# A change to a kernel

A Trainium2 kernel in raw Bass. Each change is traced through the code before it is run; then its result is given, and at the end why.

## The inputs

From the reference program:

~~~python
D_MODEL = 1024
BATCH = 1
SEQ = 512
DEPTH = 1
HEAD_DIM = 64
D_MIX = D_MODEL
D_CONV = D_MIX // 2
D_ATTN = D_MIX - D_CONV
N_HEADS = D_ATTN // HEAD_DIM
CONV_WIDTH = 3
DILATED_BRANCHES = ((128, 1), (512, 4), (2048, 16))
BLOCK = 128
D_FF = ((-(-8 * D_MODEL // 3) + 255) // 256) * 256
D_IN = 3 * D_CONV + 3 * D_ATTN
EPS = 1e-6
SSM_WIDTH = D_MODEL // 2
SSM_GROUP = 16
SSM_GROUPS = SSM_WIDTH // SSM_GROUP
SSM_STATE = 64
SSM_CHUNK_MAX = 512
DT_MIN = 1e-3
DT_MAX = 1e-1
ATTN_HEADS = 8
ATTN_WIDTH = ATTN_HEADS * HEAD_DIM
IDX_HEADS = 8
IDX_DIM = 64
IDX_SCALE = (IDX_HEADS * IDX_DIM) ** -0.5
TOPK_MAX = 256
Q_BLOCK = 128
RMS_EPS = 1e-6
IN_WIDTHS = (
    SSM_WIDTH,
    SSM_WIDTH,
    ATTN_WIDTH,
    HEAD_DIM,
    HEAD_DIM,
    ATTN_WIDTH,
    IDX_HEADS * IDX_DIM,
    IDX_DIM,
    IDX_HEADS,
    D_MODEL,
    D_MODEL,
)
IN_COLS = sum(IN_WIDTHS)
IN_SPLITS = tuple(int(s) for s in np.cumsum(IN_WIDTHS)[:-1])
_drawn_inputs = setup_inputs
def setup_inputs(seed=0):
    out = dict(first_inputs(seed))
    for name, value in second_inputs(seed + 1).items():
        if name != "x":
            out[name + "_2"] = value
    return out
def setup_inputs(seed=0):
    import zlib
    import numpy as np
    out = dict(_drawn_inputs(seed))
    spreads = {}
    factors = {'norm_g_2': 8.0,
     'b_mod_2': 8.0,
     'a_re_2': 64.0,
     'a_im_2': 64.0,
     'b_re_2': 64.0,
     'b_im_2': 64.0,
     'c_re_2': 64.0,
     'c_im_2': 64.0,
     'log_dt_2': 64.0,
     'b_glu_2': 57.596}
    for name, (base, spread) in spreads.items():
        noise = np.random.default_rng([zlib.crc32(name.encode()), seed]).standard_normal(out[name].shape)
        drawn = base * np.exp(spread * noise) if base else spread * noise
        out[name] = __import__('jax').numpy.asarray(drawn.astype(out[name].dtype))
    for name, factor in factors.items():
        out[name] = (out[name] * factor).astype(out[name].dtype)
    return out
~~~

## The kernel

This version passes the check below. Parts that the changes do not touch are left out, as marked.

~~~python
import concourse.bass as bass
from concourse import mybir
from contextlib import ExitStack
import numpy as np
F32 = mybir.dt.float32
F32R = mybir.dt.float32r
I32 = mybir.dt.int32
ALU = mybir.AluOpType
ACT = mybir.ActivationFunctionType
AX = mybir.AxisListType
P = 128
S = 512
TB = S // P
D = 1024
KD = D // P
HALF = D // 2
KH = HALF // P
HD = 64
NPAIR = 4
FF = ((-(-8 * D // 3) + 255) // 256) * 256
KF = FF // P
EPS = 1e-6
# ... lines 23 to 26 left out
IDX_SCALE = float((8 * 64) ** -0.5)
G2, NST, GP = 32, 64, 16
NCH = G2 * NST // P
LEVELS = 9
MIX_STEPS, S5_STEPS = 9, 32
Z_U, Z_GB, Z_GC, Z_Q, Z_K, Z_V = (j * HALF for j in range(6))
Y_XA, Y_ZA, Y_Q, Y_K, Y_ZB, Y_QI, Y_KI, Y_WI = 0, 512, 1024, 1536, 1664, 2176, 2688, 2752
Y_GA, Y_GB = 2760, 3784
NKI = Y_GA - Y_KI
N_MIX = 0
N_WO = N_MIX + 24
N_FF = N_WO + KD
N_DN = N_FF + 2 * KF
N_KV = N_DN + KF
N_IX = N_KV + 2
N_S5 = N_IX + 2 * NPAIR
N_AT = N_S5 + 24
# ... lines 44 to 50 stand in the diff
V_GMIX, V_CONV, V_GCONV, V_GATT, V_GFFN, V_C, V_NG, V_BMOD, V_BGLU, V_DSK, V_FG, V_GQ, V_GK = \
    0, 8, 20, 24, 28, 36, 44, 52, 76, 84, 88, 96, 97
NV1 = 98
W_ARE, W_AIM, W_LDT = 0, 16, 32
# ... lines 55 to 65 left out
def gfree_count(n):
    return n // 2 - (KF // 2 if n >= N_KV else 0)
class Steps:
    def __init__(self, eng, sem):
        self.eng, self.sem, self.base, self.k, self.i, self.per = eng, sem, 0, 0, None, 0
    def mark(self, ins):
        ins.then_inc(self.sem, 1)
        self.k += 1
        return self.k
    def need(self, k=None):
        k = self.k if k is None else k
        self.eng.wait_ge(self.sem, self.base + k if self.i is None else self.i * self.per + (self.base + k))
# ... lines 78 to 82 left out
def program(nc, io):
# ... lines 84 to 88 left out
    with ExitStack() as ctx:
        base = (nc.sbuf_base + 63) // 64 * 64
        top = [base]
        def at(name, shape, dt=F32, off=None):
            size = 4 * int(np.prod(shape[1:]))
            if off is None:
                off = top[0]
                top[0] += (size + 31) // 32 * 32
            return nc.alloc_sbuf_tensor_at(name, shape, dt, offset=off)
        def sem(name):
            return ctx.enter_context(nc.semaphore(name))
        PB = [ctx.enter_context(nc.psum_tensor(f"bank{b}", [P, S], F32)) for b in range(8)]
        SB, TBANK, OB = (PB[4], PB[5], PB[6], PB[2]), (PB[6], PB[2], PB[4], PB[5]), PB[7]
        AB = ((PB[0], PB[3]), (PB[1], PB[2]))
        xT = at("xT", [P, KD, S])
# ... lines 104 to 108 left out
        vec, svec = at("vec", [P, NV1]), at("svec", [P, NV2])
        ones = at("ones", [P, P])
        epst = at("epst", [P, 1])
        csil, mod, gs = at("csil", [P, KD]), at("mod", [P, 3 * KD]), at("gs", [P, KD])
        mx, nmx, rs, rinv = (at(n, [P, 8]) for n in ("mx", "nmx", "rs", "rinv"))
        sm = at("sm", [P, 24])
# ... lines 115 to 128 left out
        macc = at("macc", [P, 3 * D], F32, A0 + 65536)
        mraw = [at(f"mraw{s}", [P, D], F32, A0 + 77824 + 4096 * s) for s in range(2)]
        ssc, ssa = at("ssc", [P, S], F32, A0 + 86016), at("ssa", [P, S], F32, A0 + 88064)
        rc, ra = at("rc", [P, S], F32, A0), at("ra", [P, S], F32, A0 + 2048)
        nt1, nt2 = at("nt1", [P, S], F32, A0 + 4096), at("nt2", [P, S], F32, A0 + 6144)
# ... lines 134 to 139 left out
        bdg = at("bdg", [P, 2, NCH, 2 * GP], F32, S0 + 2048)
        bbT = at("bbT", [P, 2, KH, P], F32, S0 + 6144)
        craw = at("craw", [P, 2, KH, NST], F32, S0 + 10240)
        cTt = at("cTt", [P, 2, NCH, 2 * GP], F32, S0 + 12288)
# ... lines 144 to 146 left out
        out_tok = at("out_tok", [P, TB, D], F32, A0)
        B0 = A0 + 90112
        L = at("L", [P, 2, CB[4]], F32, B0)
        pT = at("pT", [P, 2, CB[4]], F32, B0 + 10240)
        qn, kn = at("qn", [P, S], F32, B0 + 20480), at("kn", [P, S], F32, B0 + 22528)
        vtok = at("vtok", [P, TB, P], F32, B0 + 24576)
        score, work = at("score", [P, CB[4]], F32, B0 + 26624), at("work", [P, CB[4]], F32, B0 + 31744)
        relu_b = [at(f"relu{s}", [P, S], F32, B0 + 36864 + 2048 * s) for s in range(2)]
        ybL = at("ybL", [P, KH, S], F32R, B0 + 31744)
# ... lines 156 to 161 stand in the diff
        qx = [at("qx0", [P, S], F32R, B0 + 20480), at("qx1", [P, S], F32R, B0 + 12288)]
        kx, kxL = at("kx", [P, S], F32R, B0 + 14336), at("kxL", [P, S], F32R, B0 + 16384)
        eb = at("eb", [P, 2, 2, S], F32, B0)
        et = [at(f"et{j}", [P, 2, S // 2], F32, B0 + 8192 + 2048 * j) for j in range(4)]
        bbS, dgS = at("bbS", [P, 2, P], F32, B0 + 24576), at("dgS", [P, P], F32, B0 + 25600)
        cpS = at("cpS", [P, 4, 2, P], F32, B0 + 36864)
        thg = at("thg", [P, S], F32, B0 + 24576)
        yg = at("yg", [P, S], F32, B0 + 40960)
        t1, t2, t3, t4, gr, gi, hr0, hr1, hi0, hi1 = (
            at(n, [P, S], F32, B0 + 2048 * j) for j, n in
            enumerate(("t1", "t2", "t3", "t4", "gr", "gi", "hr0", "hr1", "hi0", "hi1")))
        kvraw, kiraw = at("kvraw", [P, S], F32, B0), at("kiraw", [P, S], F32, B0 + 2048)
        xaS = at("xaS", [P, S], F32, B0 + 20480)
        mask1 = at("mask1", [P, S], F32, B0 + 40960)
        pw = at("pw", [P, 2, LEVELS, NCH], F32, B0 + 43008)
        vt2 = at("vt2", [P, TB, HD], F32, B0 + 43008)
        wtok = at("wtok", [P, TB, 8], F32, B0 + 44032)
        assert B0 + 44160 <= nc.sbuf_usable_end
        x_in = [sem(f"x_in{t}") for t in range(TB)]
        cst_in, mask_in, glu_full, vec_in, vecp_in, svec_in, s5_in, out_done = (
            sem(n) for n in ("cst_in", "mask_in", "glu_full", "vec_in", "vecp_in", "svec_in", "s5_in", "out_done"))
        w_full = [sem(f"w_full{s}") for s in range(2)]
        hi_done, lo_done = sem("hi_done"), sem("lo_done")
        slot_used = sem("slot_used")
        gfree = [sem(f"gfree{s}") for s in range(2)]
        m_full = [sem(f"m_full{s}") for s in range(2)]
        m_used = sem("m_used")
        vstep, astep, pstep = sem("vstep"), sem("astep"), sem("pstep")
        pe_pre, vec_cp, init_v, init_p = (sem(n) for n in ("pe_pre", "vec_cp", "init_v", "init_p"))
        r0d, xt_mm, xt_done, sq0_rdy, sq0_used, h1f, h1h, h1_done, vec_rdy, s5_cv = (
            sem(n) for n in ("r0d", "xt_mm", "xt_done", "sq0_rdy", "sq0_used", "h1f", "h1h", "h1_done", "vec_rdy",
                             "s5_cv"))
        ss_mm, ss_rd, rs_rdy, qn_rdy = (sem(n) for n in ("ss_mm", "ss_rd", "rs_rdy", "qn_rdy"))
        q_hi, q_lo, qx_hi, kx_hi = (sem(n) for n in ("q_hi", "q_lo", "qx_hi", "kx_hi"))
        vtr, vt_done, ych = sem("vtr"), sem("vt_done"), sem("ych")
        sc_ready, sc_free, nm, ex, pn = (sem(n) for n in ("sc_ready", "sc_free", "nm", "ex", "pn"))
        tr_mm, t_free, pv, o_free, yo_rdy = (sem(n) for n in ("tr_mm", "t_free", "pv", "o_free", "yo_rdy"))
        ssum, ssm, rr, nt_done = (sem(n) for n in ("ssum", "ssm", "rr", "nt_done"))
        x1_rdy, x1h, x1l = sem("x1_rdy"), sem("x1h"), sem("x1l")
        sg_rdy, a32_rdy, ah_rdy, a_done, dn_done = (sem(n) for n in ("sg_rdy", "a32_rdy", "ah_rdy", "a_done", "dn_done"))
# ... lines 202 to 208 stand in the diff
        kv_tr, kv_ev, ix_ready, relu_rdy, r_used = (sem(n) for n in ("kv_tr", "kv_ev", "ix_ready", "relu_rdy", "r_used"))
        xa_rdy, bu_done, bu_free, h_rdy, y_mm, y_free, yg_rdy, ya_h, ya_done = (
            sem(n) for n in ("xa_rdy", "bu_done", "bu_free", "h_rdy", "y_mm", "y_free", "yg_rdy", "ya_h", "ya_done"))
        e_full = [sem(f"e_full{s}") for s in range(2)]
        e_used = sem("e_used")
        th_rdy, y2h, y2_done, ybh, yb_done = (
            sem(n) for n in ("th_rdy", "y2h", "y2_done", "ybh", "yb_done"))
        mg_rdy, mgh, mg_done = sem("mg_rdy"), sem("mgh"), sem("mg_done")
        x3_rdy, xf_rdy, xf_tr, ot_done, r_fin = (sem(n) for n in ("x3_rdy", "xf_rdy", "xf_tr", "ot_done", "r_fin"))
        fin = [sem(f"fin{t}") for t in range(TB)]
        def wait(eng, s, v):
            if not (isinstance(v, int) and v <= 0):
                eng.wait_ge(s, v)
        class Slot:
            def __init__(self, first, j=0, per=0, i=0):
                c = first + j
                self.par = c % 2
                self.n = c + per * i if isinstance(i, int) else i * per + c
                self.half = c // 2 + per // 2 * i if isinstance(i, int) else i * (per // 2) + c // 2
                self.gf = self.half - (KF // 2 if c >= N_KV else 0)
            def next(self, k=2):
                s = Slot(0)
                s.par, s.n, s.half, s.gf = self.par, self.n + k, self.half + k // 2, self.gf + k // 2
                return s
# ... lines 233 to 240 left out
        def _(sp_):
# ... lines 242 to 246 left out
            def load(s, src, width=P, shape=KD):
                wait(sp_, lo_done, s.n - 1)
# ... lines 249 to 289 left out
            def at_(i, last):
                s = Slot(N_AT + 1, 0, 2, i)
                wait(sp_, lo_done, s.n - 1)
# ... lines 293 to 312 left out
        def _(pool):
# ... lines 314 to 324 left out
            with pool.Fori(0, NPAIR) as i:
                for m in range(6):
                    pool.wait_ge(m_used, i * 6 + (m + 2))
                    pool.dma_start(mraw[m % 2][:], w_mod_2[0][bass.ds(i * (2 * P) + (m // 3) * P, P),
                                                             (m % 3) * D:(m % 3 + 1) * D]).then_inc(m_full[m % 2], 16)
# ... lines 330 to 356 left out
            pool.wait_ge(slot_used, N_DN + KF)
# ... lines 358 to 398 left out
        def _(pe):
            mm = nc.tensor.matmul
            def transposes(dst, srcs, idn=ident):
                for t, src in enumerate(srcs):
                    m, kk = src.shape[1], src.shape[0]
                    ins = nc.tensor.transpose(dst[0:m, t * P:t * P + kk], src, idn[0:kk, 0:kk])
                return ins
            def products(s, terms):
                pe.wait_ge(lo_done, s.n + 1)
                for k, rh, rl, o, a, z in terms:
                    mm(o, blk(wH[s.par], k), rh, start=a, stop=False)
                    mm(o, blk(wH[s.par], k), rl, start=False, stop=False)
                    ins = mm(o, blk(wL[s.par], k), rh, start=False, stop=z)
                if z:
                    ins.then_inc(slot_used, 1)
            def project(s, m=P, each=None):
                wait(pe, gfree[s.par], s.gf)
                pe.wait_ge(lo_done, s.n + 1)
                o = PB[s.par][0:m, :]
                for k in range(KD):
                    a, b = wH[s.par][:, k * P:k * P + m], wL[s.par][:, k * P:k * P + m]
                    if each is not None:
                        pe.wait_ge(each, k + 1)
                    mm(o, a, hH[:, k, :], start=(k == 0), stop=False)
                    mm(o, a, hL[:, k, :], start=False, stop=False)
                    ins = mm(o, b, hH[:, k, :], start=False, stop=(k == KD - 1))
                ins.then_inc(slot_used, 1)
# ... lines 426 to 442 left out
            def blkc(b):
                return slice(b * P, (b + 1) * P)
            def attend(a, v, vcol):
# ... lines 446 to 451 left out
                wait(pe, o_free, a + 1)
                for hh in range(2):
                    r = slice(HD * hh, HD * hh + HD)
                    pe.wait_ge(t_free, a * 8 + (4 * hh + 4 + 4))
                    for kb in range(TB):
                        ins = mm(OB[r, P * kb:S], v[:, kb, vcol(hh)], pT[:, hh, OFF[kb]:OFF[kb + 1]],
                                 start=(kb == 0), stop=(kb == TB - 1), skip_group_check=True)
                    ins.then_inc(pv, 1)
            for s in (y_mm, y_mm, ix_ready, xf_tr):
                pe.nop().then_inc(s, 1)
# ... lines 462 to 465 left out
            for t in range(TB):
                pe.wait_ge(x_in[t], 16)
                for k in range(KD):
                    if t == 0 and k == KD - 1:
                        pe.wait_ge(vec_cp, 1)
                    ins = transposes(PB[k][:, t * P:(t + 1) * P], [x_tok[:, t, k * P:(k + 1) * P]])
                    if t == TB - 1:
                        ins.then_inc(xt_mm, 1)
            for k in range(KD):
                pe.wait_ge(sq0_rdy, k + 1)
                mm(PB[0][:], ones[:], (sqx, a32)[k % 2][:], start=(k == 0), stop=(k == KD - 1),
                   skip_group_check=True).then_inc(sq0_used, 1)
# ... lines 478 to 484 left out
            def head_sums(a, ks):
                freed(pe, ks)
                pe.wait_ge(sc_free, a * 8 + 4)
                for e, sq in enumerate((sqq, sqk)):
                    mm(SB[e][:], bdones, sq[:], start=True, stop=True).then_inc(ss_mm, 1)
            def mix(i, last):
# ... lines 491 to 493 left out
                transposes(PB[3], [vT[:, blkc(b)] for b in range(TB)]).then_inc(vtr, 1)
# ... lines 495 to 507 left out
            def out_half(sl, half, k0=0, k1=KH):
                pe.wait_ge(lo_done, sl.n + 1)
                o = PB[sl.par + 2 * half]
                for k in range(k0, k1):
# ... lines 512 to 514 left out
                    mm(o[:], blk(wH[sl.par], f), mixH[:, f, :], start=a, stop=False)
                    mm(o[:], blk(wH[sl.par], f), mixL[:, f, :], start=False, stop=False)
                    ins = mm(o[:], blk(wL[sl.par], f), mixH[:, f, :], start=False, stop=z)
                if half and z:
                    ins.then_inc(slot_used, 1)
            project(Slot(0), each=h1_done)
            project(Slot(1))
            project(Slot(2))
            freed(pe, Slot(0, 2))
            head_sums(0, Slot(1))
            with pe.Fori(0, NPAIR - 1) as i:
                mix(i, False)
            mix(NPAIR - 1, True)
            for s in range(2):
                out_half(Slot(N_WO, s), 1, 0, KH - 1)
            pe.wait_ge(ssum, 1)
            mm(PB[4][:], ones[:], ssc[:], start=True, stop=True).then_inc(ssm, 1)
# ... lines 532 to 537 stand in the diff
                    pe.wait_ge(gfree[s], sl.gf)
                    out_half(sl, 0)
                    out_half(sl, 1)
            project(Slot(N_FF), each=x1l)
# ... lines 542 to 555 stand in the diff
                for s in range(2):
                    sl = Slot(N_DN, s, 2, i)
                    pe.wait_ge(lo_done, sl.n + 1)
                    kf = i * 2 + s
                    rh, rl = (t[:, bass.ds(kf, 1), :].rearrange("p k t -> p (k t)") if not isinstance(i, int)
                              else t[:, kf, :] for t in (aH, aL))
                    if first:
                        pe.wait_ge(a_done, kf + 1)
                    for d in (range(KD) if not first or s else (2, 3, 4, 5, 6, 7, 0, 1)):
                        a, z = first and s == 0, last and s == 1
                        if a and d == 0:
                            pe.wait_ge(a_done, KF)
                        if a and d == 6:
                            pe.wait_ge(mod_cp, 1)
                        mm(PB[d][:], blk(wH[s], d), rh, start=a, stop=False, skip_group_check=True)
                        mm(PB[d][:], blk(wH[s], d), rl, start=False, stop=False, skip_group_check=True)
                        ins = mm(PB[d][:], blk(wL[s], d), rh, start=False, stop=z, skip_group_check=True)
                        if z and d < KD - 1:
                            ins.then_inc(dn_done, 1)
                    ins.then_inc(slot_used, 1)
            down(0, True, False)
# ... lines 577 to 591 stand in the diff
                           ).then_inc(s5_tr, 1)
            freed(pe, Slot(N_KV, 0))
            transposes(PB[3], [kvraw[:, blkc(b)] for b in range(TB)]).then_inc(kv_tr, 1)
            freed(pe, Slot(N_KV, 1))
            transposes(PB[2], [kiraw[0:NKI, blkc(b)] for b in range(TB)]).then_inc(kv_tr, 1)
            with pe.Fori(0, NPAIR) as i:
                project(Slot(N_IX, 0, 2, i))
                project(Slot(N_IX, 1, 2, i))
# ... lines 600 to 612 left out
            def y_out(j, c):
# ... lines 614 to 617 left out
                for e, h in enumerate(((hr0, hr1)[c % 2], (hi0, hi1)[c % 2])):
                    ins = mm(OB[:], cpS[:, c, e, :], h[:], start=False, stop=(c == 3 and e == 1), skip_group_check=True)
                ins.then_inc(y_mm, 1)
            def b_in(j, c):
# ... lines 622 to 626 left out
                for e in range(2):
                    ins = mm((SB if c % 2 == 0 else TBANK)[e][:], bbS[r, e, :], xaS[r, :], start=True, stop=True)
                ins.then_inc(bu_done, 1)
# ... lines 630 to 689 left out
            def to_tokens(i):
                for s in range(2):
                    pe.wait_ge(xf_rdy, i * 2 + (s + 1))
                    wait(pe, ot_done, i * 2 + 1)
                    transposes(TBANK[s], [(t3, t4)[s][:, blkc(b)] for b in range(TB)]).then_inc(xf_tr, 1)
# ... lines 695 to 702 left out
            for t in range(TB):
                ins = mm(PB[4][:, t:t + 1], gr[:, blkc(t)], ones[:, 0:1], start=True, stop=True)
            ins.then_inc(ssm, 1)
        @block.scalar
        def _(act):
            A = nc.scalar.activation
            def copy(o, i_, scale=1.0):
                return A(o, i_, ACT.Copy, scale=scale)
            def split_hi(s):
                act.wait_ge(w_full[s.par], s.half * 16 + 16)
                wait(act, slot_used, s.n - 1)
                copy(wH[s.par][:], raw[s.par][:]).then_inc(hi_done, 1)
            def used(s):
                act.wait_ge(slot_used, s.n + 1)
            def rsqrt(o, ps, scale, k, done):
                act.wait_ge(ssm, k)
                A(o, ps, ACT.Ln, bias=epst[:, 0:1], scale=scale).then_inc(astep, 1)
                a_n[0] += 1
                act.wait_ge(astep, a_n[0])
                A(o, o, ACT.Exp, scale=-0.5).then_inc(done, 1)
            a_n = [0]
            def load_set(n):
                nc.scalar.add_instruction(mybir.InstLoadActFuncSet(
                    name=nc.get_next_instruction_name(), act_func_set_id=n, ins=[], outs=[]))
# ... lines 727 to 734 left out
            for k in range(KD):
                act.wait_ge(xt_done, k + 1)
                wait(act, sq0_used, k - 1)
                A((sqx, a32)[k % 2][:], xT[:, k, :], ACT.Square).then_inc(sq0_rdy, 1)
# ... lines 739 to 741 left out
            A(r1[:], PB[0][:], ACT.Ln, bias=epst[:, 0:1], scale=1.0 / D).then_inc(astep, 1)
            a_n[0] += 1
            act.wait_ge(astep, a_n[0])
            A(r1[:], r1[:], ACT.Exp, scale=-0.5).then_inc(rr, 1)
            split_hi(Slot(1))
            for k in range(KD):
                act.wait_ge(h1f, k + 1)
                copy(hH[:, k, :], (sg, a32)[k % 2][:]).then_inc(h1h, 1)
            act.wait_ge(vec_rdy, 1)
            A(csil[:], vec[:, V_C:V_C + KD], ACT.Silu).then_inc(trig_a, 1)
            act.wait_ge(trig_r, 1)
            A(sp[:, 6:8, :], sp[:, 4:6, :], ACT.Sin).then_inc(trig_a, 1)
            def qkv(first, i, a):
                s = [Slot(first, j, 6, i) for j in range(3)]
                wait(act, qn_rdy, a)
                wait(act, ss_mm, a * 2)
                for sl, dst, sq in ((s[0], qraw, sqq), (s[1], kraw, sqk)):
                    used(sl)
                    copy(dst[:], PB[sl.par][:])
                    A(sq[:], PB[sl.par][:], ACT.Square).then_inc(gfree[sl.par], 1)
                    split_hi(sl.next())
                used(s[2])
                wait(act, vtr, a)
                copy(vT[:], PB[s[2].par][:]).then_inc(gfree[s[2].par], 1)
            def head_rsqrt(a):
                for e, r in enumerate((rq, rk)):
                    act.wait_ge(ss_mm, a * 2 + (e + 1))
                    A(r[:], SB[e][:], ACT.Ln, bias=epst[:, 0:1], scale=1.0 / HD).then_inc(ss_rd, 1)
                    act.wait_ge(ss_rd, a * 2 + (e + 1))
                    A(r[:], r[:], ACT.Exp, scale=-0.5).then_inc(rs_rdy, 1)
            def softmax(a):
                for hh in range(2):
                    act.wait_ge(nm, a * 2 + (hh + 1))
                    for b in range(TB):
                        c = 4 * hh + b
                        l = L[:, hh, CB[b]:CB[b + 1]]
                        ins = A(l, l, ACT.Exp, bias=nmx[:, c:c + 1], accum_out=rs[:, c:c + 1])
                    ins.then_inc(ex, 1)
# ... lines 780 to 785 left out
            def mix(i, last):
# ... lines 787 to 789 left out
                if not (isinstance(i, int) and i == 0):
                    wait(act, ych, i + 1)
# ... lines 792 to 796 left out
                for e in range(2):
                    r = slice(HD * e, HD * e + HD)
                    copy(k1[e][0:HD, :], kn[r, :])
                    ins = copy(k1[e][HD:P, :], kn[r, :])
                ins.then_inc(q_hi, 1)
# ... lines 802 to 807 left out
                A(dyn(mixH, i), yc[:], ACT.Identity, scale=vec[:, bass.ds(i + V_GCONV, 1)]).then_inc(ych, 1)
# ... lines 809 to 819 left out
                A(dyn(mixH, i + KH), OB[:], ACT.Identity, scale=vec[:, bass.ds(i + V_GATT, 1)]).then_inc(o_free, 1)
            def dyn(t, k):
                return t[:, k, :] if isinstance(k, int) else t[:, bass.ds(k, 1), :].rearrange("p k t -> p (k t)")
            for s, n in ((t_free, 4), (ych, 1), (y_free, 1), (o_free, 1)):
                for _ in range(n):
                    act.nop().then_inc(s, 1)
# ... lines 826 to 833 left out
            with act.Fori(0, KD // 2) as i:
                for s in range(2):
                    sl, d = Slot(N_WO, s, 2, i), i * 2 + s
                    used(sl)
                    split_hi(sl.next())
                    act.wait_ge(x1_rdy, d + 1)
                    A(sqx[:], dyn(xT, d), ACT.Square)
                    A(dyn(hH, d), dyn(xT, d), ACT.Identity, scale=vec[:, bass.ds(d + V_GFFN, 1)]).then_inc(x1h, 1)
            rsqrt(r1[:], PB[4][:], 1.0 / D, 3, rr)
            load_set(18)
            with act.Fori(0, KF) as i:
                g_, u_ = Slot(N_FF, 0, 2, i), Slot(N_FF, 1, 2, i)
                used(g_)
                split_hi(g_.next())
                freed(act, g_)
                A(sg[:], gt[:], ACT.Silu).then_inc(sg_rdy, 1)
                used(u_)
# ... lines 851 to 868 stand in the diff
            kv, ki = Slot(N_KV, 0), Slot(N_KV, 1)
            used(kv)
            act.wait_ge(e_out, 16 * NCH)
            copy(kvraw[:], PB[0][:]).then_inc(gfree[0], 1)
            split_hi(kv.next())
            used(ki)
            copy(kiraw[0:NKI, :], PB[1][0:NKI, :]).then_inc(gfree[1], 1)
            act.wait_ge(gfree[1], Slot(N_KV, 1).gf + 1)
            copy(kx[0:HD, :], kiraw[0:HD, :])
            copy(kx[HD:P, :], kiraw[0:HD, :]).then_inc(kx_hi, 1)
            split_hi(ki.next())
# ... lines 880 to 887 left out
            act.nop().then_inc(relu_rdy, 1)
            act.nop().then_inc(relu_rdy, 1)
            with act.Fori(0, NPAIR) as i:
                q, z = Slot(N_IX, 0, 2, i), Slot(N_IX, 1, 2, i)
                used(q)
                wait(act, ix_ready, i * 6 + 1)
# ... lines 894 to 897 left out
                for hh in range(2):
                    for b in range(1, TB):
# ... lines 900 to 902 left out
                        A(relu_b[u % 2][:, 0:P * (b + 1)], SB[u % 2][:, 0:P * (b + 1)], ACT.Relu,
                          scale=IDX_SCALE).then_inc(relu_rdy, 1)
                A(dyn(szb, i), PB[1][:], ACT.Silu).then_inc(gfree[1], 1)
# ... lines 906 to 910 left out
            act.nop().then_inc(gfree[xa.par], 1)
            split_hi(xa.next())
            def s5(j, last):
                for c in range(4):
                    s = Slot(N_S5 + 1, GATE[c], 6, j)
                    used(s)
                    A(dyn((tga, tgb)[c % 2], j * 2 + c // 2), PB[s.par][:], ACT.Tanh, scale=0.5).then_inc(gfree[s.par], 1)
# ... lines 918 to 920 left out
                    if c == 1:
                        s = Slot(N_S5 + 1, ZA, 6, j)
                        used(s)
                        A(dyn(sza, j), PB[s.par][:], ACT.Silu).then_inc(gfree[s.par], 1)
                        split_hi(s.next())
                if not last:
# ... lines 927 to 930 left out
                    act.nop().then_inc(gfree[s.par], 1)
# ... lines 932 to 938 left out
                wait(act, ya_done, j + 1)
                A(yg[:], OB[:], ACT.Gelu_apprx_tanh).then_inc(y_free, 1)
# ... lines 941 to 946 left out
            def att(i, last):
# ... lines 948 to 953 left out
                A(thg[:], PB[3][:], ACT.Tanh, bias=hbg[:, bass.ds(i, 1)], scale=0.5).then_inc(th_rdy, 1)
# ... lines 955 to 976 left out
            def out2(i, last):
                for s in range(2):
# ... lines 979 to 985 left out
                    A((t3, t4)[s][:], dyn(xT, d), ACT.Identity, scale=vec[:, bass.ds(d + V_FG, 1)]).then_inc(xf_rdy, 1)
# ... lines 987 to 991 left out
            A(sm[:, 12:16], PB[4][:, 0:4], ACT.Ln, bias=epst[:, 0:1], scale=1.0 / D).then_inc(astep, 1)
            a_n[0] += 1
            act.wait_ge(astep, a_n[0])
            A(sm[:, 16:20], sm[:, 12:16], ACT.Exp, scale=-0.5).then_inc(rr, 1)
            act.wait_ge(r_fin, 1)
            for t in range(1, TB, 2):
                A(out_tok[:, t, :], out_tok[:, t, :], ACT.Copy, scale=sm[:, 16 + t:17 + t]).then_inc(fin[t], 1)
        @block.vector
        def _(dve):
            v = nc.vector
            TT, TS, STT = v.tensor_tensor, v.tensor_scalar, v.scalar_tensor_tensor
# ... lines 1003 to 1008 left out
                return t[:, bass.ds(k, 1)] if not isinstance(k, int) else t[:, k:k + 1]
            def split_lo(s):
                dve.wait_ge(hi_done, s.n + 1)
# ... lines 1012 to 1026 stand in the diff
            v.memset(epst[:], EPS).then_inc(init_v, 1)
            v.memset(ones[:], 1.0)
            mark(v.memset(cuP[:, 0:2], 0.0))
            dve.wait_ge(svec_in, 16 * 3)
            for e in range(2):
                ins = v.tensor_copy(row2[32:48, e * HD:(e + 1) * HD], ldt[32:48, e:e + 1].broadcast_to([NCH, HD]))
            ins.then_inc(r0d, 1)
# ... lines 1034 to 1063 left out
            seq(lambda: TT(th, aim, par(0), MU),
                lambda: TS(n, th, 1 / TWO_PI, MAGIC, MU, AD),
                lambda: TS(n, n, MAGIC, None, SU),
                lambda: STT(th, n, -C1, th, MU, AD),
                lambda: STT(th, n, -C2, th, MU, AD),
                lambda: STT(th, n, -C3, th, MU, AD),
                lambda: TS(r, th, PI, -PI, ALU.min, ALU.max),
                lambda: TS(par(5), th, TWO_PI / 4, None, AD),
                lambda: TS(t, par(5), PI, -TWO_PI, ALU.is_gt, MU),
                lambda: TT(par(5), par(5), t, AD),
                lambda: TS(par(5), par(5), PI, -PI, ALU.min, ALU.max))
            need()
            v.tensor_copy(par(3), par(5)).then_inc(trig_r, 1)
            for k in range(KD):
                dve.wait_ge(xt_mm, k + 1)
                v.tensor_copy(xT[:, k, :], PB[k][:]).then_inc(xt_done, 1)
            dve.wait_ge(pe_pre, 2)
            mark(v.tensor_copy(vec[:], PB[1][:, 0:NV1]))
            need()
# ... lines 1083 to 1090 stand in the diff
            for k in range(KD):
                wait(dve, h1_done, k - 1)
                STT((sg, a32)[k % 2][:], xT[:, k, :], vec[:, V_GMIX + k:V_GMIX + k + 1], r1[:], MU, MU).then_inc(h1f, 1)
                if k:
                    h1_low(k - 1)
            h1_low(KD - 1)
            split_lo(Slot(1))
            def qk_norm(a):
                dve.wait_ge(rs_rdy, a * 2 + 1)
                STT(qn[:], qraw[:], vec[:, V_GQ:V_GQ + 1], rq[:], MU, MU)
                dve.wait_ge(rs_rdy, a * 2 + 2)
                STT(kn[:], kraw[:], vec[:, V_GK:V_GK + 1], rk[:], MU, MU).then_inc(qn_rdy, 1)
            def score_max(a, masks):
                for hh in range(2):
# ... lines 1105 to 1111 left out
                    TS(nmx[:, 4 * hh:4 * hh + 4], mx[:, 4 * hh:4 * hh + 4], -1.0, None, MU).then_inc(nm, 1)
            def normalise(a):
                for hh in range(2):
# ... lines 1115 to 1117 left out
                    for b in range(TB):
                        l = L[:, hh, CB[b]:CB[b + 1]]
                        ins = TS(l, l, rinv[:, 4 * hh + b:4 * hh + b + 1], None, MU)
                    ins.then_inc(pn, 1)
            def mod_rows(i, ms):
                for m in ms:
                    dve.wait_ge(m_full[m % 2], i * 48 + 16 * (m // 2 + 1))
                    wait(dve, m_used, i * 6 + m + 1)
                    o = macc[:, (m % 3) * D:(m % 3 + 1) * D]
                    STT(o, mraw[m % 2][:], col(csil, i * 2 + m // 3), o, MU, AD).then_inc(m_used, 1)
            def mix(i, last):
# ... lines 1129 to 1135 left out
                TS(cv[:], cuP[:, 2:S + 2], col(vec, i + (V_CONV + 8)), None, MU).then_inc(gfree[gc.par], 1)
# ... lines 1137 to 1143 left out
                mark(STT(cv[:], cuP[:, 1:S + 1], col(vec, i + (V_CONV + 4)), cv[:], MU, AD))
                need()
                mark(STT(cv[:], cuP[:, 0:S], col(vec, i + V_CONV), cv[:], MU, AD))
                used(gb)
                need()
                wait(dve, ych, i + 1)
                TT(yc[:], PB[gb.par][:], cv[:], MU).then_inc(gfree[gb.par], 1)
                score_max(i, [mask1[:, S - P * (b + 1):S] for b in range(TB)])
                split_lo(gb.next())
                dve.wait_ge(ych, i + 2)
                mark(TT(ssc[:], ssc[:], sqc[:], AD))
                mark(STT(dyn(mixL, i), yc[:], col(vec, i + V_GCONV), dyn(mixH, i).bitcast(F32), MU, SU))
                if last:
                    need()
                    dve.nop().then_inc(cv_split, 1)
                mod_rows(i, range(0, 2))
# ... lines 1160 to 1168 stand in the diff
                mark(STT(dyn(mixL, i + KH), yo[:], col(vec, i + V_GATT), dyn(mixH, i + KH).bitcast(F32), MU, SU))
            dve.wait_ge(init_p, 1)
            dve.wait_ge(mask_in, 16)
            for j in range(3):
                split_lo(Slot(0, j).next())
            with dve.Fori(0, NPAIR - 1) as i:
                st.enter(i, MIX_STEPS)
                mix(i, False)
                st.leave(NPAIR - 1)
# ... lines 1178 to 1188 stand in the diff
                    used(sl)
                    mark(TT(wo1[:], PB[s][:], rc[:], MU))
                    TT(wo2[:], PB[2 + s][:], ra[:], MU).then_inc(gfree[s], 1)
                    need()
                    mark(TT(dyn(xT, d), dyn(xT, d), wo1[:], AD))
                    freed(dve, sl)
                    need()
                    TT(dyn(xT, d), dyn(xT, d), wo2[:], AD).then_inc(x1_rdy, 1)
                    if s or not first:
                        split_lo(sl.next())
                    dve.wait_ge(x1h, d + 1)
                    mark(TT(ss1[:], ss1[:], sqx[:], AD))
                    STT(dyn(hL, d), dyn(xT, d), col(vec, d + V_GFFN), dyn(hH, d).bitcast(F32), MU, SU).then_inc(x1l, 1)
                    need()
                    mark(v.memset(m8[:, 0, 0:1], 0.0))
            out_block(0, True)
            with dve.Fori(1, KD // 2) as i:
                st.enter(i - 1, 8)
                out_block(i)
# ... lines 1208 to 1215 stand in the diff
                TT(gt[:], PB[0][:], r1[:], MU).then_inc(gfree[0], 1)
                split_lo(g_.next())
                used(u_)
                TT(ut[:], PB[1][:], r1[:], MU).then_inc(gfree[1], 1)
                split_lo(u_.next())
                dve.wait_ge(sg_rdy, i + 1)
                freed(dve, u_)
                TT(a32[:], sg[:], ut[:], MU).then_inc(a32_rdy, 1)
                dve.wait_ge(ah_rdy, i + 1)
                TT(dyn(aL, i), a32[:], dyn(aH, i).bitcast(F32), SU).then_inc(a_done, 1)
            sn, cs = par(6), par(7)
            nr, ni, den, rd, crr, cri, t = (par(k) for k in (12, 13, 14, 8, 15, 16, 10))
            def decay():
                seq(lambda: TT(par(12), are, par(0), MU))
                exp(par(1), par(12))
            def gains_1():
# ... lines 1232 to 1239 left out
            def gains_2():
# ... lines 1241 to 1247 left out
            def powers(k0, k1):
                if k0 == 0:
                    mark(v.tensor_copy(pw[:, 0, 0, :], cs))
                    mark(v.tensor_copy(pw[:, 1, 0, :], sn))
                for k in range(k0, k1):
                    c, s = pw[:, 0, k, :], pw[:, 1, k, :]
                    need()
                    mark(TT(par(9), c, s, SU))
                    mark(TT(par(10), c, s, AD))
                    need()
                    mark(STT(pw[:, 1, k + 1, :], c, 2.0, s, MU, MU))
                    mark(TT(pw[:, 0, k + 1, :], par(9), par(10), MU))
            def modulation():
                dve.wait_ge(mod_mm, 1)
                mark(TT(mod[:], PB[6][:, 0:3 * KD], vec[:, V_BMOD:V_BMOD + 3 * KD], AD))
                need()
# ... lines 1264 to 1272 stand in the diff
            need()
# ... lines 1274 to 1280 stand in the diff
                if d < KD - 1:
                    dve.wait_ge(dn_done, d + 1)
# ... lines 1283 to 1292 stand in the diff
                    ).then_inc(h2_done, 1)
            for d in range(KD):
                wait(dve, h2_done, d - 1)
                STT((sg, a32)[d % 2][:], xT[:, d, :], gs[:, d:d + 1], r1[:], MU, MU).then_inc(h2f, 1)
# ... lines 1297 to 1302 stand in the diff
                return par(k).unsqueeze(2).broadcast_to([P, NCH, GP])
            tb_ = [t[:, 0:NCH * GP].rearrange("p (s q) -> p s q", q=GP) for t in (t3, t4, gr, gi)]
            mark(TT(tb_[0], braw[:, 0], over(15), MU))
            mark(TT(tb_[1], braw[:, 1], over(16), MU))
            mark(TT(tb_[2], braw[:, 1], over(15), MU))
            mark(TT(tb_[3], braw[:, 0], over(16), MU))
            need()
            for g2 in range(2):
                r = slice(HD * g2, HD * g2 + HD)
# ... lines 1312 to 1317 stand in the diff
            v.tensor_copy(kn[HD:P, :], kvraw[0:HD, :]).then_inc(kdup, 1)
            split_lo(Slot(N_KV, 1).next())
            dve.wait_ge(kx_hi, 1)
            TT(kxL[0:HD, :], kiraw[0:HD, :], kx[0:HD, :].bitcast(F32), SU)
            TT(kxL[HD:P, :], kiraw[0:HD, :], kx[0:HD, :].bitcast(F32), SU).then_inc(kdup, 1)
            for e in range(2):
                dve.wait_ge(s5_tr, 1 + e)
                for g2 in range(2):
                    src = PB[4 + e][0:HD, :].rearrange("n (s g q) -> n s g q", g=2, q=GP)[:, :, g2, :]
                    ins = TS(cTt[HD * g2:HD * g2 + HD, e, :, GP * g2:GP * g2 + GP], src, (1.0, -1.0)[e], None, MU)
            ins.then_inc(s5_cv, 1)
# ... lines 1329 to 1331 left out
            with dve.Fori(0, NPAIR) as i:
# ... lines 1333 to 1337 left out
                for hh in range(2):
                    for b in range(1, TB):
                        u = 3 * hh + b - 1
                        dve.wait_ge(relu_rdy, i * 6 + (u + 1 + 2))
                        wait(dve, r_used, i * 6 + u + 1)
# ... lines 1343 to 1362 left out
            def gelu_low(j):
                dve.wait_ge(ya_h, j + 1)
                STT(dyn(yaL, j), yg[:], 1.0, dyn(yaH, j).bitcast(F32), MU, SU).then_inc(ya_done, 1)
# ... lines 1366 to 1417 left out
            def att(i, last):
# ... lines 1419 to 1425 left out
                STT(dyn(sza, i), thg[:], 1.0, dyn(sza, i), AD, MU).then_inc(gfree[1], 1)
                dve.wait_ge(y2h, i + 1)
                STT(dyn(y2L, i), dyn(sza, i), 0.5, dyn(y2H, i).bitcast(F32), MU, SU).then_inc(y2_done, 1)
# ... lines 1429 to 1435 left out
                STT(dyn(ybL, i), dyn(szb, i), 1.0, dyn(ybH, i).bitcast(F32), MU, SU).then_inc(yb_done, 1)
# ... lines 1437 to 1441 left out
            with dve.Fori(0, KD // 2) as i:
                st.enter(i, 3)
                for s, tg in enumerate((tga, tgb)):
# ... lines 1445 to 1447 left out
                    STT(dyn(tg, i * 2 + 1), dyn(tg, i * 2 + 1), 1.0, AB[s][1][:], AD, MU).then_inc(gfree[s], 1)
# ... lines 1449 to 1454 left out
                for e in range(2):
                    d = i * 2 + e
                    dve.wait_ge(mgh, d + 1)
                    STT(dyn(hL, d), dyn(tga, d), 0.5, dyn(hH, d).bitcast(F32), MU, SU).then_inc(mg_done, 1)
# ... lines 1459 to 1462 left out
            def residual(i, j, last=False):
                sl, d, s = Slot(N_O2, j, 2, i), i * 2 + j, j % 2
                used(sl)
                STT(dyn(xT, d), PB[s][:], col(mod, d + 2 * KD), dyn(xT, d), MU, AD).then_inc(x3_rdy, 1)
# ... lines 1467 to 1481 left out
            with dve.Fori(0, KD // 2 - 2) as i:
# ... lines 1483 to 1487 left out
            residual(KD // 2 - 1, 0, True)
            tokens(KD // 2 - 2)
            residual(KD // 2 - 1, 1, True)
            tokens(KD // 2 - 1)
# ... lines 1492 to 1498 stand in the diff
_INS = ["x", "g_mix", "w_in", "conv_w", "g_q", "g_k", "g_conv_out", "g_attn_out", "w_out", "g_ffn", "w_gate", "w_up",
        "w_down", "c_2", "norm_g_2", "w_mod_2", "b_mod_2", "w_in_2", "a_re_2", "a_im_2", "b_re_2", "b_im_2", "c_re_2",
        "c_im_2", "d_skip_2", "log_dt_2", "w_glu_2", "b_glu_2", "w_a_o_2", "w_b_o_2", "w_out_2", "final_g_2"]
def kernel(**inputs):
# ... lines 1503 to 1510 left out
    args.append(nc.dram_tensor("out_0_dram", (1, S, D), F32, kind="ExternalOutput").ap())
# ... lines 1512 to 1514 left out
~~~

## The check

Each version is built for the chip and then run in the instruction-level simulator with its race detector on. The run must end, and the outputs must be finite and agree with the reference within bounds. A version can fail by a data race, a semaphore race, a deadlock, NaN or inf, wrong values, a read of memory that it has not written, or a refusal by the build. The simulator fills memory that was never written with NaN and refuses most reads of bytes that still belong to an earlier tile. The race detector takes semaphore waits and drains, with what follows from them, as order. Queue order serves between TensorE's matmuls and transposes, except in the row-tile case below; on another engine it does not order a compute instruction's write after an earlier compute instruction's read, whatever the distance. It also counts as data races, when nothing orders them, two engines on one PSUM bank and 32-partition quadrant, reads included; two matmuls from different row tiles of one tiling mode into one bank and quadrant; and two Pool instructions in which different Q7 cores both read or both write the same 16 partitions, the cores being counted from each operand's start partition. A wait on an engine's compute instruction covers its earlier compute instructions. Most reads of SBUF or PSUM bytes last written under another tensor's name are refused, padding included.

## Change 1, to the kernel above

~~~diff
--- before.py
+++ after.py
@@ -44,7 +44,7 @@
 N_AB = N_AT + 8
 N_O2 = N_AB + 8
 N_END = N_O2 + KD
-MOD_AT = 8
+SQ_ADDED = 4
 GATE, ZA, XA = (0, 1, 3, 4), 2, 5
 CB = [0, 128, 384, 768, 1280]
 OFF = [0, 512, 896, 1152, 1280]
@@ -156,6 +156,7 @@
         r1, gt, ut, sg, a32, sqx = (at(n, [P, S], F32, B0 + 26624 + 2048 * j) for j, n in
                                     enumerate(("r1", "gt", "ut", "sg", "a32", "sqx")))
         ss1 = at("ss1", [P, S], F32, B0 + 38912)
+        sq2 = (sg, a32, sqx, ss1, at("sq24", [P, S], F32, B0 + 40960), gt, ut, at("sq27", [P, S], F32, B0 + 20480))
         q1 = [at(f"q1{e}", [P, S], F32R, B0 + 26624 + 2048 * e) for e in range(2)]
         k1 = [at(f"k1{e}", [P, S], F32R, B0 + 30720 + 2048 * e) for e in range(2)]
         k1L = at("k1L", [P, S], F32R, B0 + 34816)
@@ -202,7 +203,8 @@
         mod_mm, pw_rdy, e_out = sem("mod_mm"), sem("pw_rdy"), sem("e_out")
         mod_cp = sem("mod_cp")
         cv_split = sem("cv_split")
-        sq2_rdy, sq2_used, h2f, h2h, h2_done = (sem(n) for n in ("sq2_rdy", "sq2_used", "h2f", "h2h", "h2_done"))
+        sq2_rdy, sq2_sum, sq2_used, h2f, h2h, h2_done = (
+            sem(n) for n in ("sq2_rdy", "sq2_sum", "sq2_used", "h2f", "h2h", "h2_done"))
         trig_a, trig_r = sem("trig_a"), sem("trig_r")
         kdup, bd_rdy, s5_tr, s5_ev, bb_rdy, rot_rdy = (
             sem(n) for n in ("kdup", "bd_rdy", "s5_tr", "s5_ev", "bb_rdy", "rot_rdy"))
@@ -532,6 +534,10 @@
             mm(PB[5][:], ones[:], ssa[:], start=True, stop=True).then_inc(ssm, 1)
             for s in range(2):
                 out_half(Slot(N_WO, s), 1, KH - 1)
+            pe.wait_ge(m_used, 6 * NPAIR + 3)
+            for c in range(3 * KD):
+                ins = mm(PB[6][:, c:c + 1], macc[:, blkc(c)], ones[:, 0:1], start=True, stop=True)
+            ins.then_inc(mod_mm, 1)
             with pe.Fori(1, KD // 2) as i:
                 for s in range(2):
                     sl = Slot(N_WO, s, 2, i)
@@ -542,14 +548,7 @@
             pe.wait_ge(ssum, 2)
             mm(PB[4][:], ones[:], ss1[:], start=True, stop=True).then_inc(ssm, 1)
             project(Slot(N_FF, 1))
-            with pe.Fori(1, MOD_AT) as i:
-                for s in range(2):
-                    project(Slot(N_FF, s, 2, i))
-            pe.wait_ge(m_used, 6 * NPAIR + 3)
-            for c in range(3 * KD):
-                ins = mm(PB[6][:, c:c + 1], macc[:, blkc(c)], ones[:, 0:1], start=True, stop=True)
-            ins.then_inc(mod_mm, 1)
-            with pe.Fori(MOD_AT, KF) as i:
+            with pe.Fori(1, KF) as i:
                 for s in range(2):
                     project(Slot(N_FF, s, 2, i))
             def down(i, first, last):
@@ -577,15 +576,17 @@
             with pe.Fori(1, KF // 2 - 1) as i:
                 down(i, False, False)
             down(KF // 2 - 1, False, True)
-            for d in range(KD):
+            pe.wait_ge(x1_rdy, KD + 1)
+            for d in range(SQ_ADDED, KD):
                 pe.wait_ge(sq2_rdy, d + 1)
-                mm(PB[0][:], ones[:], (sqx, a32)[d % 2][:], start=(d == 0), stop=(d == KD - 1),
-                   skip_group_check=True).then_inc(sq2_used, 1)
+                mm(PB[0][:], ones[:], sq2[d][:], start=(d == SQ_ADDED), stop=False)
+            pe.wait_ge(sq2_sum, 1)
+            mm(PB[0][:], ones[:], sq2[0][:], start=False, stop=True).then_inc(sq2_used, 1)
+            project(Slot(N_KV, 0), each=h2_done)
+            project(Slot(N_KV, 1), NKI)
             pe.wait_ge(s5_in, 64)
             for e in range(2):
                 transposes(PB[4 + e], [craw[:, e, k, :] for k in range(KH)]).then_inc(s5_tr, 1)
-            project(Slot(N_KV, 0), each=h2_done)
-            project(Slot(N_KV, 1), NKI)
             pe.wait_ge(bd_rdy, 1)
             for e in range(2):
                 transposes(PB[6 + e], [bdg[:, e, 4 * j:4 * j + 4, :].rearrange("p s q -> p (s q)") for j in range(KH)]
@@ -851,18 +852,19 @@
                 split_hi(u_.next())
                 act.wait_ge(a32_rdy, i + 1)
                 copy(dyn(aH, i), a32[:]).then_inc(ah_rdy, 1)
-            with act.Fori(0, KF // 2) as i:
+            load_set(6)
+            with act.Fori(0, KF // 2 - 1) as i:
                 for s in range(2):
                     sl = Slot(N_DN, s, 2, i)
                     used(sl)
                     split_hi(sl.next())
-            load_set(6)
+            split_hi(Slot(N_KV, 0))
             for d in range(KD):
                 act.wait_ge(x1_rdy, KD + d + 1)
-                wait(act, sq2_used, d - 1)
-                A((sqx, a32)[d % 2][:], xT[:, d, :], ACT.Square).then_inc(sq2_rdy, 1)
-            act.wait_ge(sq2_used, KD)
+                A(sq2[d][:], xT[:, d, :], ACT.Square).then_inc(sq2_rdy, 1)
+            act.wait_ge(sq2_used, 1)
             rsqrt(r1[:], PB[0][:], 1.0 / D, 3, rr)
+            split_hi(Slot(N_KV, 1))
             for d in range(KD):
                 act.wait_ge(h2f, d + 1)
                 A(hH[:, d, :], (sg, a32)[d % 2][:], ACT.Identity, bias=mod[:, d:d + 1]).then_inc(h2h, 1)
@@ -1012,15 +1014,14 @@
                 TT(wL[s.par][:], raw[s.par][:], wH[s.par][:].bitcast(F32), SU).then_inc(lo_done, 1)
             def used(s):
                 dve.wait_ge(slot_used, s.n + 1)
-            def newton(r, ss, scale, ta, tb):
-                mark(TS(ta, ss, scale, EPS, MU, AD))
-                mark(TT(tb, r, r, MU))
+            def mean(ss, scale, ta):
+                return mark(TS(ta, ss, scale, EPS, MU, AD))
+            def newton(r, ta, tb):
+                mark(STT(tb, r, -0.5, r, MU, MU))
                 need()
                 mark(TT(tb, tb, ta, MU))
                 need()
-                mark(TS(tb, tb, -0.5, 1.5, MU, AD))
-                need()
-                return mark(TT(r, r, tb, MU))
+                return mark(STT(r, tb, 1.5, r, AD, MU))
             for s, n in ((sc_free, 4), (m_used, 3), (r_used, 3), (bu_free, 2), (e_used, 2), (h_rdy, 1), (ot_done, 1), (ya_done, 1)):
                 for _ in range(n):
                     dve.nop().then_inc(s, 1)
@@ -1083,8 +1084,10 @@
             mark(TS(hbg[:], vec[:, V_BGLU + KH:V_BGLU + 2 * KH], 0.5, None, MU))
             TS(vec[:, V_GQ:V_GQ + 1], vec[:, V_GQ:V_GQ + 1], HD ** -0.5, None, MU).then_inc(vec_rdy, 1)
             split_lo(Slot(0))
+            dve.wait_ge(astep, 1)
+            mean(PB[0][:], 1.0 / D, gt[:])
             dve.wait_ge(rr, 1)
-            need(newton(r1[:], PB[0][:], 1.0 / D, gt[:], ut[:]))
+            need(newton(r1[:], gt[:], ut[:]))
             def h1_low(k):
                 dve.wait_ge(h1h, k + 1)
                 TT(hL[:, k, :], (sg, a32)[k % 2][:], hH[:, k, :].bitcast(F32), SU).then_inc(h1_done, 1)
@@ -1160,9 +1163,11 @@
                 normalise(i)
                 if not last:
                     split_lo(Slot(3, 3, 6, i).next())
-                    mod_rows(i, range(2, 4))
+                mod_rows(i, range(2, 4))
+                if not last:
                     split_lo(Slot(3, 4, 6, i).next())
-                    mod_rows(i, range(4, 6))
+                mod_rows(i, range(4, 6))
+                if not last:
                     split_lo(Slot(3, 5, 6, i).next())
                 dve.wait_ge(o_free, i + 2)
                 mark(TT(ssa[:], ssa[:], sqa[:], AD))
@@ -1178,11 +1183,15 @@
             mix(NPAIR - 1, True)
             need()
             v.memset(ss1[:], 0.0).then_inc(ssum, 1)
+            dve.wait_ge(astep, 2)
+            mean(PB[4][:], 1.0 / HALF, nt1[:])
             dve.wait_ge(rr, 2)
-            need(newton(rc[:], PB[4][:], 1.0 / HALF, nt1[:], nt2[:]))
+            need(newton(rc[:], nt1[:], nt2[:]))
+            dve.wait_ge(astep, 3)
+            mean(PB[5][:], 1.0 / HALF, nt1[:])
+            dve.wait_ge(rr, 3)
+            need(newton(ra[:], nt1[:], nt2[:]))
             split_lo(Slot(N_WO).next())
-            dve.wait_ge(rr, 3)
-            need(newton(ra[:], PB[5][:], 1.0 / HALF, nt1[:], nt2[:]))
             def out_block(i, first=False):
                 for s in range(2):
                     sl, d = Slot(N_WO, s, 2, i), i * 2 + s
@@ -1208,8 +1217,10 @@
                 st.leave(KD // 2 - 1)
             need()
             v.memset(m8[:, 0, 0:1], 0.0).then_inc(ssum, 1)
+            dve.wait_ge(astep, 4)
+            mean(PB[4][:], 1.0 / D, gt[:])
             dve.wait_ge(rr, 4)
-            need(newton(r1[:], PB[4][:], 1.0 / D, gt[:], ut[:]))
+            need(newton(r1[:], gt[:], ut[:]))
             def gate(i):
                 g_, u_ = Slot(N_FF, 0, 2, i), Slot(N_FF, 1, 2, i)
                 used(g_)
@@ -1264,9 +1275,7 @@
                 dve.nop().then_inc(mod_cp, 1)
                 mark(STT(gs[:], mod[:, KD:2 * KD], 1.0, vec[:, V_NG:V_NG + KD], AD, MU))
             dve.wait_ge(trig_a, 2)
-            pieces = (decay, gains_1, gains_2, lambda: powers(0, 4), lambda: powers(4, LEVELS - 1),
-                      lambda: mod_rows(NPAIR - 1, (2, 3)), lambda: mod_rows(NPAIR - 1, (4, 5)), lambda: None, modulation)
-            assert len(pieces) == MOD_AT + 1
+            pieces = (decay, gains_1, gains_2, lambda: powers(0, 4), lambda: powers(4, LEVELS - 1), modulation)
             for i, piece in enumerate(pieces):
                 gate(i)
                 piece()
@@ -1274,7 +1283,7 @@
             v.tensor_copy(par(17), par(9)).then_inc(pw_rdy, 1)
             with dve.Fori(len(pieces), KF) as i:
                 gate(i)
-            with dve.Fori(0, KF // 2) as i:
+            with dve.Fori(0, KF // 2 - 1) as i:
                 for s in range(2):
                     split_lo(Slot(N_DN, s, 2, i).next())
             for d in range(KD):
@@ -1283,10 +1292,15 @@
                 else:
                     dve.wait_ge(slot_used, N_DN + KF)
                 TT(xT[:, d, :], xT[:, d, :], PB[d][:], AD).then_inc(x1_rdy, 1)
-            v.memset(cTt[:], 0.0)
-            mark(v.memset(bdg[:], 0.0))
+            dve.wait_ge(sq2_rdy, SQ_ADDED)
+            for b in sq2[1:SQ_ADDED]:
+                need(mark(TT(sq2[0][:], sq2[0][:], b[:], AD)))
+            dve.nop().then_inc(sq2_sum, 1)
+            split_lo(Slot(N_KV, 0))
+            dve.wait_ge(astep, 5)
+            mean(PB[0][:], 1.0 / D, gt[:])
             dve.wait_ge(rr, 5)
-            need(newton(r1[:], PB[0][:], 1.0 / D, gt[:], ut[:]))
+            need(newton(r1[:], gt[:], ut[:]))
             def h2_low(d):
                 dve.wait_ge(h2h, d + 1)
                 STT(hL[:, d, :], (sg, a32)[d % 2][:], mod[:, d:d + 1], hH[:, d, :].bitcast(F32), AD, SU
@@ -1297,6 +1311,9 @@
                 if d:
                     h2_low(d - 1)
             h2_low(KD - 1)
+            split_lo(Slot(N_KV, 1))
+            v.memset(cTt[:], 0.0)
+            mark(v.memset(bdg[:], 0.0))
             dve.wait_ge(s5_in, 64)
             dve.wait_ge(e_out, 16 * NCH)
             def over(k):
@@ -1312,6 +1329,7 @@
                 mark(TT(bdg[r, 0, :, GP * g2:GP * g2 + GP], tb_[0][r], tb_[1][r], SU))
                 ins = TT(bdg[r, 1, :, GP * g2:GP * g2 + GP], tb_[2][r], tb_[3][r], AD)
             ins.then_inc(bd_rdy, 1)
+            need()
             split_lo(Slot(N_KV, 0).next())
             freed(dve, Slot(N_KV, 0))
             v.tensor_copy(kn[0:HD, :], kvraw[0:HD, :])
@@ -1492,7 +1510,9 @@
             v.memset(m8[:, 0, 0:1], 0.0).then_inc(ssum, 1)
             dve.wait_ge(rr, 6)
             dve.wait_ge(ot_done, KD + 1)
-            need(newton(sm[:, 16:20], PB[4][:, 0:4], 1.0 / D, sm[:, 12:16], sm[:, 8:12]))
+            mean(PB[4][:, 0:4], 1.0 / D, sm[:, 0:4])
+            need()
+            need(newton(sm[:, 16:20], sm[:, 0:4], sm[:, 8:12]))
             dve.nop().then_inc(r_fin, 1)
             for t in range(0, TB, 2):
                 TS(out_tok[:, t, :], out_tok[:, t, :], sm[:, 16 + t:17 + t], None, MU).then_inc(fin[t], 1)
~~~

### Trace

1. Inventory, in diff order.
   - `MOD_AT` gives way to `SQ_ADDED = 4`.
   - `sq2` is a tuple of eight buffers, with new names at B0+40960 and B0+20480. Semaphore `sq2_sum` is new.
   - PE: the 24 modulation matmuls into PB[6] move before the w_out loop. The square sum now reads `sq2[4..7]`, then `sq2[0]`. The `craw` transposes move behind the two KV projections.
   - ACT: `load_set(6)` moves earlier, the w_down split loop loses one trip, two explicit splits appear, and the squares go to `sq2[d]`.
   - DVE: `newton` is split into `mean` and `newton`, with waits on `astep` 1 to 5. All `mod_rows` run in the last mix. Six pieces remain. Three adds, explicit `split_lo` calls, later memsets and one `need()` appear. The final statistic uses `sm[:, 0:4]`.

2. Layout of `sq2`. Relative to B0: r1 26624, gt 28672, ut 30720, sg 32768, a32 34816, sqx 36864, ss1 38912, sq24 40960 to 43008, sq27 20480 to 22528. The entries are disjoint, and none reaches r1 or `pw` at 43008. Pool's `eb` and `et` end at 16384. The tuple has eight entries, so `sq2[7]` exists.

3. Does sq24 destroy something read later? It shares bytes with `mask1` and `yg`. The printed reads of `mask1` are in stage one's `score_max`, and `yg` is written by Gelu before its read. Lines 1343 to 1362 and the second attention are left out, so a later `mask1` read cannot be excluded. sq27 shares bytes with `qn`, `qx0` and `xaS`; `qn` belongs to stage one.

4. Modulation counts. `m_used` starts with 3 nops, and four mixes of six STTs give 27. PE waits for `6 * NPAIR + 3` = 27. In the last mix, m=5 waits `m_full[1]` at 144+48=192, which is 12 loads of 16, and `m_used` at 24. The count then is 3+18+5=26, and value 24 covers the STT of m=2 on the same `macc` slice. Pool's last load waits 18+7=25, reached after 22 STTs. No cycle arises.

5. PB[6] ownership. It is TBANK[0] in the mixes. PE waits `t_free` at 3*8+12=36, which is 4 nops plus 32, before the last PV product, so its readers are done. The w_out blocks use banks 0 to 3, sums use 4 and 5, and gate/up uses 0 and 1. `down` touches bank 6 only after `mod_cp`. DVE reads the bank in the sixth piece after `mod_mm`. The result survives until it is read.

6. `macc` at A0+65536 shares space with the FFN activations. The modulation matmuls now come earlier, and DVE waits `mod_mm` in piece 5. If `aL` starts at A0+45056 (its line is left out), column 10 is the first over `macc`, written after that piece. The move widens the margin.

7. `newton` arithmetic. tb = -0.5 r², then tb·ta, then (tb+1.5)·r, which is the Newton step for 1/sqrt(ta). The `need()` after the first STT also covers the mark of `mean`. Between rc and ra, `need(newton(...))` finishes before `nt1` is rewritten.

8. Is `astep` n the right Ln? The first normalisation gives 1, rc 2, ra 3, FFN 4, second norm 5 and final 6, as `a_n` starts at 0 and printed uses follow that order. The PSUM skill page treats two engines on one bank and quadrant as a collision. Each `mean` waits for the ACT Ln on its bank, which is that bank's only read in the sequence. Exp then works in SBUF. PE rewrites PB[4] only after `ssum` 2, behind the mean of PB[4], and PB[0] only after `h1_done` or `h2_done`.

9. The `split_lo(Slot(N_WO).next())` move behind `rr` 3. It needs the ACT split inside the w_out loop, which follows the left-out rc and ra work. PE supplies `ssm` 2 before it, so nothing waits in a circle.

10. Weight slots. N_DN=76, KF=22, N_KV=98. The shortened loop splits slots 78 to 97 (last trip i=9: 96, 97). `split_hi(98)` waits `slot_used` 97, so slot 96 is free. `split_hi(99)` waits 98. Loads of 98 and 99 need `lo_done` 97 and 98, both met in DVE's shortened loop. DVE's `split_lo(98)` needs `hi_done` 99, issued before the squares. `split_lo(99)` follows the h2 loop, which needs ACT only past its own `split_hi(99)`. Each slot is split once, in order.

11. Square phase. After w_out `x1_rdy` is 8; the residuals take it to 16. ACT writes `sq2[d]` after 9+d. PE waits 9, so DVE has read PB[0], then waits `sq2_rdy` 5 to 8. DVE waits 4 and runs three adds with `need` after each, then increments `sq2_sum`. All eight squares are summed once: start is on d=4 and stop on the last product. The first write clears the bank's bits and later ones accumulate, as the Trainium skill's PSUM page states.

12. Reuse of the square buffers. ACT's earlier read of a32 (the copy into `aH`) and its later write are tied through `ah_rdy`, `a_done` and `x1_rdy`. gt and ut were last touched by DVE or by ACT before those increments. DVE rewrites gt only after `astep` 5, behind `sq2_used` 1, which covers every PE read. The h2 writes to sg and a32 wait for `rr` 5.

13. Activation set. Set 6 is loaded after the last Silu. Until the next Ln, ACT runs Copy and Square, and the skill's ScalarE page puts the cheap functions in every set.

14. PE projects 98 (`h2_done`, `lo_done` 99) and 99 (`lo_done` 100) with no need of `bd_rdy` or `s5_tr`. PB[1], PB[4] and PB[5] were last read by residuals covered by `h2_done`. DVE's memsets of `cTt` and `bdg` precede the marked products and their `need()`, so later writes are ordered. ACT reaches `split_hi(kv.next())` from `used(kv)`, so DVE's `hi_done` 101 is met. DVE's `s5_tr` waits come after PE's projections, which by then need nothing more from DVE.

15. Final statistic: `rr` 6 implies ACT's Ln finished with PB[4]. `sm[:, 0:4]` is written, then read after `need()`; columns 8 to 12 are the scratch.

16. Weighing. Counts, banks and slots close. The riskiest new access is ACT's write of sq24 over `mask1`; the printed `score_max` reads end before `x1_rdy`, which ACT waits for. What remains is the unseen use of those bytes. The forecast is a pass.

Verdict before the run: it passes the check (chance of passing: 82 in 100).

### Result

The version passed the check. It also gave the right result on a Trainium2 chip.

## Why change 1 passed

A near version read memory that it had not written, or went out of bounds:

~~~text
RuntimeError: Attempt to read data for sbuf tensor macc_97 (id: 54) accessed memory that's potentially conflicting with
  - aL_77 (line 97, 
~~~

From that version to this one (the hunks that bear on the fault; one other is left out):

~~~diff
--- before.py
+++ after.py
@@ -534,4 +535,8 @@
             for s in range(2):
                 out_half(Slot(N_WO, s), 1, KH - 1)
+            pe.wait_ge(m_used, 6 * NPAIR + 3)
+            for c in range(3 * KD):
+                ins = mm(PB[6][:, c:c + 1], macc[:, blkc(c)], ones[:, 0:1], start=True, stop=True)
+            ins.then_inc(mod_mm, 1)
             with pe.Fori(1, KD // 2) as i:
                 for s in range(2):
@@ -560,4 +565,6 @@
                         if a and d == 0:
                             pe.wait_ge(a_done, KF)
+                        if a and d == 6:
+                            pe.wait_ge(mod_cp, 1)
                         mm(PB[d][:], blk(wH[s], d), rh, start=a, stop=False, skip_group_check=True)
                         mm(PB[d][:], blk(wH[s], d), rl, start=False, stop=False, skip_group_check=True)
@@ -576,9 +583,4 @@
             pe.wait_ge(sq2_sum, 1)
             mm(PB[0][:], ones[:], sq2[0][:], start=False, stop=True).then_inc(sq2_used, 1)
-            pe.wait_ge(x1_rdy, KD + 2)
-            pe.wait_ge(m_used, 6 * NPAIR + 3)
-            for c in range(3 * KD):
-                ins = mm(PB[1][:, c:c + 1], macc[:, blkc(c)], ones[:, 0:1], start=True, stop=True)
-            ins.then_inc(mod_mm, 1)
             project(Slot(N_KV, 0), each=h2_done)
             project(Slot(N_KV, 1), NKI)
@@ -1162,7 +1164,9 @@
                 if not last:
                     split_lo(Slot(3, 3, 6, i).next())
-                    mod_rows(i, range(2, 4))
+                mod_rows(i, range(2, 4))
+                if not last:
                     split_lo(Slot(3, 4, 6, i).next())
-                    mod_rows(i, range(4, 6))
+                mod_rows(i, range(4, 6))
+                if not last:
                     split_lo(Slot(3, 5, 6, i).next())
                 dve.wait_ge(o_free, i + 2)
@@ -1267,10 +1271,10 @@
             def modulation():
                 dve.wait_ge(mod_mm, 1)
-                mark(TT(mod[:], PB[1][:, 0:3 * KD], vec[:, V_BMOD:V_BMOD + 3 * KD], AD))
+                mark(TT(mod[:], PB[6][:, 0:3 * KD], vec[:, V_BMOD:V_BMOD + 3 * KD], AD))
                 need()
-                return mark(STT(gs[:], mod[:, KD:2 * KD], 1.0, vec[:, V_NG:V_NG + KD], AD, MU))
+                dve.nop().then_inc(mod_cp, 1)
+                mark(STT(gs[:], mod[:, KD:2 * KD], 1.0, vec[:, V_NG:V_NG + KD], AD, MU))
             dve.wait_ge(trig_a, 2)
-            pieces = (decay, gains_1, gains_2, lambda: powers(0, 4), lambda: powers(4, LEVELS - 1),
-                      lambda: mod_rows(NPAIR - 1, (2, 3)), lambda: mod_rows(NPAIR - 1, (4, 5)))
+            pieces = (decay, gains_1, gains_2, lambda: powers(0, 4), lambda: powers(4, LEVELS - 1), modulation)
             for i, piece in enumerate(pieces):
                 gate(i)
@@ -1298,5 +1302,4 @@
             dve.wait_ge(rr, 5)
             need(newton(r1[:], gt[:], ut[:]))
-            need(modulation())
             def h2_low(d):
                 dve.wait_ge(h2h, d + 1)
~~~

The easiest place to break was the life of `macc`. The near version failed there: its message names a read of `macc_97` in bytes conflicting with `aL_77`. It ran the modulation products after w_down, from `macc` into `PB[1]`, when `gate` had already filled `aL`.

This version issues `mm(PB[6][:, c:c + 1], macc[:, blkc(c)], ...)` before the w_out loop, so before any gate or up projection on the PE queue. `gate` needs `used(u_)` before it writes `aL`, and that projection stands behind the 24 products. `modulation`, the sixth piece, also waits for `mod_mm`.

The early place needs all rows finished. `mod_rows(i, range(2, 4))` and `mod_rows(i, range(4, 6))` now run in the last mix too, so `m_used` reaches 3 + 24 = 27, the value PE awaits. Left as gate pieces, they would have waited for projections queued behind that PE wait (not run).

The result then stays in `PB[6]`, which w_out, gate and up do not use. `down` enters bank 6 only after `mod_cp`, raised once DVE's read is complete.

The deciding rule, that most reads of SBUF or PSUM bytes last written under another tensor's name are refused, comes from the check and the message. The offset of `aL` is left out; the message shows the overlap.

The trace in hindsight. The forecast was right. Step 6 decided it, with steps 4 and 5 for the count of 27 and the bank. 

Step 6 took A0+45056 for `aL` as a condition; the message confirms that `aL` and `macc` conflict, not that offset. Step 3 left open a later read of `mask1` under sq24 in left-out lines; the pass shows that none is harmed. Step 5 relied on left-out readers that raise `t_free`, and step 9 on left-out ACT work before the w_out loop. Step 13 counted Square among the functions in every set, while the ScalarE page's list names relu, copy, identity and abs; the correct run on the chip settles it for this kernel.

To carry over. When a product that reads an accumulator is moved across phases, check that its last read precedes the first write of any tensor laid over those bytes, and that every row it needs is added before the new place without waiting on work queued behind it.
